# A change to a kernel

A Trainium2 kernel in raw Bass. Each change is traced through the code before it is run; then its result is given, and at the end why.

## The inputs

From the reference program:

~~~python
D_MODEL = 2048
BATCH = 1
SEQ = 256
DEPTH = 1
HEAD_DIM = 128
N_HEADS_SB = (D_MODEL // HEAD_DIM) // 2
N_HEADS_DSA = (D_MODEL // HEAD_DIM) - N_HEADS_SB
SB_WIDTH = N_HEADS_SB * HEAD_DIM
DSA_WIDTH = N_HEADS_DSA * HEAD_DIM
IDX_HEADS = 16
IDX_DIM = 64
TOPK_MAX = 256
ROPE_THETA = 500000.0
ROPE_FRACTION = 4
D_FF = 5504
CONV_WIDTH = 3
Q_BLOCK = 128
EPS = 1e-6
NEG_BIG = -1e30
COL_SIZES = (
    SB_WIDTH, SB_WIDTH, SB_WIDTH,
    DSA_WIDTH, HEAD_DIM, HEAD_DIM,
    IDX_HEADS * IDX_DIM, IDX_DIM,
    IDX_HEADS,
)
IN_COLS = sum(COL_SIZES)
SPLIT_POINTS = tuple(int(v) for v in np.cumsum(COL_SIZES)[:-1])
_first_inputs = first_inputs
_narrow_inputs = first_inputs
DEPTH_2 = 2
CHUNK = 64
A_HEADS = 6
A_DIM = A_HEADS * HEAD_DIM
B_HEADS = 6
B_Q_LORA = 512
B_KV_LORA = 256
B_NOPE = 128
B_ROPE = 64
B_V = 128
B_DIM = B_HEADS * B_V
ROPE_THETA_2 = 10000.0
C_HEADS = 4
C_QK = 64
C_V = 2 * C_QK
C_DIM = C_HEADS * C_V
REL_BUCKETS = 32
REL_MAX_DIST = 128
def setup_inputs(seed=0):
    out = dict(first_inputs(seed))
    for name, value in second_inputs(seed + 1).items():
        if name != "x":
            out[name + "_2"] = value
    return out
def setup_inputs(seed=0):
    import zlib
    import numpy as np
    out = dict(_drawn_inputs(seed))
    spreads = {}
    factors = {'norm_g_2': 8.0,
     'b_forget_2': 4.833,
     'mla_q_norm_g_2': 8.0,
     'w_uq_2': 4.701,
     'mla_kv_norm_g_2': 8.0,
     'w_ukv_2': 3.452,
     'lambda_q1_2': 8.0,
     'lambda_k1_2': 8.0,
     'lambda_q2_2': 64.0,
     'lambda_k2_2': 64.0,
     'diff_subln_g_2': 8.0,
     'rel_bias_2': 2.907,
     'final_norm_g_2': 8.795}
    for name, (base, spread) in spreads.items():
        noise = np.random.default_rng([zlib.crc32(name.encode()), seed]).standard_normal(out[name].shape)
        drawn = base * np.exp(spread * noise) if base else spread * noise
        out[name] = __import__('jax').numpy.asarray(drawn.astype(out[name].dtype))
    for name, factor in factors.items():
        out[name] = (out[name] * factor).astype(out[name].dtype)
    return out
~~~

## The kernel

This version passes the check below. Parts that the changes do not touch are left out, as marked.

~~~python
from contextlib import ExitStack
import numpy as np
import concourse.bass as bass
from concourse import mybir
F32 = mybir.dt.float32
F32R = mybir.dt.float32r
I32 = mybir.dt.int32
ALU = mybir.AluOpType
ACT = mybir.ActivationFunctionType
AX = mybir.AxisListType
P = 128
T = 256
D = 2048
KT = D // P
# ... lines 15 to 20 left out
QSB, KSB, VSB, QDS, KDS, VDS, QIX, KIX, WIX = 0, 1024, 2048, 3072, 4096, 4224, 4352, 5376, 5440
TOPK = 64
DFF = 5504
FT = DFF // P
# ... lines 25 to 40 left out
GR = 1024
# ... lines 42 to 54 left out
    for off, half in ((0, 16), (16, 8)):
# ... lines 56 to 68 left out
def build_program(nc, x, c, positions, w_ada, b_ada, norm1_g, w_in, sb_norm_g, dsa_norm_g, w_out, norm2_g,
# ... lines 70 to 75 left out
    with ctx:
# ... lines 77 to 79 left out
        with nc.sbuf_tensor("SPARE", [P, 4 * D], F32) as SPARE:
# ... lines 81 to 86 left out
        BIG = sb("BIG", 2 * W2)
        RAWT = sb("RAWT", RAW * 2 * GR)
        WHI, WLO = sb("WHI", HL * GR, F32R), sb("WLO", HL * GR, F32R)
        AD = sb("AD", 5 * 1024)
        WK = sb("WK", 3072)
        KX = sb("KX", 256)
        CST = sb("CST", C_W)
# ... lines 94 to 96 left out
        SM = sb("SM", 388)
        PS = ctx.enter_context(nc.psum_tensor("PS", [P, 8, 512], F32))
        sems = {}
        def S(name):
            if name not in sems:
                sems[name] = ctx.enter_context(nc.semaphore(name))
            return sems[name]
# ... lines 104 to 106 left out
        ident = CST[:, C_ID:C_ID + P]
        ones = CST[:, C_ONE:C_ONE + P]
        HHv = HH[:, :].rearrange("p (k t) -> p k t", t=T)
        HLv = HLO[:, :].rearrange("p (k t) -> p k t", t=T)
# ... lines 111 to 113 left out
        B1 = BIG[:, 0:2 * W1].rearrange("p (h w) -> p h w", h=2)
        B2 = BIG[:, 0:2 * W2].rearrange("p (h w) -> p h w", h=2)
# ... lines 116 to 122 stand in the diff
        ST = SM[:, 128:160]
        WCOL = SM[:, 160:176]
        NMX, SUMS, RINV = SM[:, 176:180], SM[:, 180:184], SM[:, 184:188]
        NLAM = SM[:, 188:190]
        BFG = SM[:, 192:204]
        LFG = SM[:, 204:216].rearrange("p (h a) -> p h a", h=2)
# ... lines 129 to 135 left out
        def ge(eng, sem, v):
            if isinstance(v, int) and v <= 0:
                return
            eng.wait_ge(sem, v)
# ... lines 140 to 149 left out
            def add(self, name, k=1):
                self.n[name] = self.n.get(name, 0) + k
                return self.n[name]
            def at(self, name):
                return self.n.get(name, 0)
# ... lines 155 to 210 left out
        for gs in range(g):
# ... lines 212 to 219 left out
        def hi(act, gs, reg, per_slot, j, size):
            q = 2 * gs + j
            if j == 0:
                act.wait_ge(raw_in[gs % RAW], reg * per_slot + uses[gs])
            ge(act, S("mm_done"), reg * 2 + (q - 3))
            r = raw_slot(gs)[:, j * size:(j + 1) * size]
            act.activation(WHI[:, (q % HL) * GR:(q % HL) * GR + size], r, ACT.Copy).then_inc(S("hi_done"), 1)
        def lo(dve, gs, reg, j, size):
            q = 2 * gs + j
            dve.wait_ge(S("hi_done"), reg * 2 + (q + 1))
            r = raw_slot(gs)[:, j * size:(j + 1) * size]
            h = WHI[:, (q % HL) * GR:(q % HL) * GR + size]
            dve.tensor_tensor(WLO[:, (q % HL) * GR:(q % HL) * GR + size], r, h.bitcast(F32), ALU.subtract)\
               .then_inc(S("lo_done"), 1)
# ... lines 234 to 257 left out
        HEAD_BANK = (7, 5, 7, 6)
# ... lines 259 to 262 left out
        def ada_load(sp, u, kt):
# ... lines 264 to 273 left out
            src = wada_v[:, kt, v * 1024:v * 1024 + 1024] if isinstance(u, int) else \
                wada_v[:, kt, bass.ds(u * 1024, 1024)]
            sp.dma_start(ada_slot(u, kt), src).then_inc(head_in[t % 12] if ada_head(u) else ada_in[kt % 4], 16)
        def ada_landed(eng, u, kt):
            if ada_head(u):
                t = u * KT + kt
                eng.wait_ge(head_in[t % 12], 16 * (t // 12 + 1))
            else:
# ... lines 282 to 288 stand in the diff
        def ada_mac(dve, u, kt):
# ... lines 290 to 292 left out
            if kt == 0:
# ... lines 294 to 297 left out
                dve.tensor_scalar(acc, w, CS[:, 0:1], None, ALU.mult).then_inc(S("ada_mac"), 1)
            else:
                dve.wait_ge(S("ada_mac"), ada_done(u, kt))
                dve.scalar_tensor_tensor(acc, w, CS[:, kt:kt + 1], acc, ALU.mult, ALU.add)\
                   .then_inc(S("ada_mac"), 1)
        def ada_reduce(pe, u, bank=7):
            if ada_head(u):
                bank = HEAD_BANK[u]
            pe.wait_ge(S("ada_mac"), ada_done(u, KT))
# ... lines 307 to 324 left out
        def ada_out(dve, u, bank=7):
# ... lines 326 to 330 left out
            dve.tensor_tensor(MODC[:, sl], PS[:, bank, 0:8], BADA[:, sl], ALU.add).then_inc(S("ada_out"), 1)
# ... lines 332 to 338 left out
        def chunk_sp(sp, ph, it, par, n=None, ada=None):
# ... lines 340 to 381 left out
        def first_hooks(who, prep, lead=3):
# ... lines 383 to 412 left out
        def first_out(act, pc, count):
            act.wait_ge(S("mm_done"), count)
            for h in range(2):
                o = 0
                for i, (c0, n) in enumerate(pc.cols):
                    op = act.activation(B1[:, h, c0:c0 + n], PS[:, 2 * (pc.cn % 2 if pc.cn > 2 else pc.cn) + h, o:o + n],
                                        ACT.Copy)
                    o += n
# ... lines 421 to 428 stand in the diff
            if who == "sp":
# ... lines 430 to 438 stand in the diff
                (piece_pe if who == "pe" else piece_act if who == "act" else piece_dve)(eng, pc, hooks)
            for t in sorted(beside):
# ... lines 441 to 457 left out
        def piece_pe(pe, pc, after, stat=None):
# ... lines 459 to 495 left out
        def block2_input(eng, who, l, first=None, second=None, beside=None, stat=None, lat_stat=None):
# ... lines 497 to 501 left out
                def at(gi, fn):
                    hooks.setdefault(gi, []).append(fn)
# ... lines 504 to 518 left out
            if who != "sp":
                for t in sorted(beside):
                    if t >= 112:
                        for fn in beside[t]:
# ... lines 523 to 578 stand in the diff
                xs = Xv[:, h, col:col + 512]
                ps = PS[:, 4 * c + t, :]
# ... lines 581 to 599 stand in the diff
                    eng.tensor_tensor(xs, xs, tmp, ALU.add).then_inc(S("x_add"), 1)
        RSQRT_SEED = 1597463007.0
        def rsqrt(dve, r, y, t, ms, chain):
# ... lines 603 to 608 left out
            dve.scalar_tensor_tensor(r, t, 1.5, y, ALU.add, ALU.mult).then_inc(S("rm_r"), 1)
        def rms(eng, who, parts, widths, tally, chain=None):
# ... lines 611 to 640 left out
        def rms_x(eng, who, x0, tally, chain=None):
# ... lines 642 to 654 left out
        def prep_norm(eng, who, tally, chain=None, x0=None):
# ... lines 656 to 669 left out
            def go(eng, kp):
                if who == "pe":
                    ge(eng, S("h_dve"), kp - 1)
                turn_split(eng, who, kp, tally, lambda j, h: XN[:, h, (2 * kp + j) * P:(2 * kp + j + 1) * P],
                           lambda kt: SCOL[:, kt:kt + 1], lambda kt: MODC[:, kt:kt + 1],
                           (6, 4, 6, 4, 7, 6, 7, 6)[kp])
# ... lines 676 to 683 left out
            def go(eng, kp):
                if who == "pe":
                    eng.wait_ge(S("x_add"), x0 + 2 * (kp // 2 + 1))
                    if kp in (2, 3):
                        eng.wait_ge(S("h_dve"), tally.at("ts") - 1)
                if who == "act" and kp == 4:
                    eng.wait_ge(S("mm_done"), 2 * place[f"w_in_2{l}"][0])
                turn_split(eng, who, kp, tally, lambda j, h: Xv[:, h, (2 * kp + j) * P:(2 * kp + j + 1) * P],
                           scale, None, X_BANKS[kp], TAIL[:, 0:1024])
# ... lines 693 to 695 left out
            def go(eng, kt):
                if who == "dve" and kt == 1:
                    add(eng)
                for kp in range(4):
                    if kt == at[kp]:
                        prep(eng, kp)
            return go
        def late_x(who, prep, add=None):
# ... lines 704 to 709 left out
        def turn_split(eng, who, kp, tally, src, scale, bias, bank=None, ft=None, dst=None):
# ... lines 711 to 738 left out
        def input_norm(who, l, tally, chain=None):
# ... lines 740 to 784 left out
        def turn(eng, who, jobs, tally, bank=None):
# ... lines 786 to 823 left out
        def softmax_steps(eng, who, jobs, tally, chain=None, banks=None):
# ... lines 825 to 901 left out
        def softmax_heads(eng, who, jobs, tally, chain=None, beside=None):
# ... lines 903 to 1014 left out
        def gate_row_in(sp, z, c, dst):
            row = gate_dram[z].ap().rearrange("(c k) p -> c (k p)", c=2)[c:c + 1, :]
            sp.dma_start(dst, row.broadcast_to((P, 1024))).then_inc(S("gr_row"), 16)
        UPN = 22
        def run_up(eng, who, prep, stat=None):
# ... lines 1020 to 1064 left out
        def b1(h, col, n=P):
            return B1[:, h, col:col + n]
# ... lines 1067 to 1087 stand in the diff
                          start=True, stop=True)
                mm = pe.matmul(PS[:, SB_Z[hp] + a, T:384], b1(1, KSB + h * P), b1(1, QSB + h * P), start=True, stop=True)
# ... lines 1090 to 1114 stand in the diff
            mm.then_inc(S("sb_o"), 1)
        def sb_z_dve(dve, hp):
            dve.wait_ge(S("sb_z"), hp + 1)
            mask = CST[:, C_SBM:C_SBM + 384].unsqueeze(1).broadcast_to((P, 2, 384))
            dve.scalar_tensor_tensor(pair_view(SBZ[hp]), PS[:, SB_Z[hp]:SB_Z[hp] + 2, 0:384], SBS, mask, ALU.mult,
# ... lines 1120 to 1164 stand in the diff
                op.then_inc(S("ds_turned"), 1)
        def ds_norm(eng, who, tally, chain=None):
            if who == "act":
                eng.wait_ge(S("sm_o_out"), 8)
            rms(eng, who, [(B1[:, h, QDS:QDS + 1024], B1[:, h, QIX:QIX + 1024]) for h in range(2)], [1024] * 2,
                tally, chain)
        def ds_scale(dve):
# ... lines 1172 to 1216 stand in the diff
        M8 = TR0[:, 0:16]
        IXG = [(0, list(range(0, 8))), (0, list(range(8, 16)))] + [(1, list(range(4 * i, 4 * i + 4))) for i in range(4)]
# ... lines 1219 to 1221 left out
        def ix_pe(pe, gi):
# ... lines 1223 to 1230 left out
            mm.then_inc(S("ix_mm"), 1)
# ... lines 1232 to 1289 left out
        TURN_AT = [30, 31, 32, 33, 34, 48, 49, 50, 51, 52, 54, 55, 66, 67, 73, 74, 80, 81]
# ... lines 1291 to 1318 left out
        def block1_beside(eng, who, tally, chain=None):
            todo = {}
            def at(t, fn):
                todo.setdefault(t, []).append(fn)
# ... lines 1323 to 1340 left out
            if dve:
# ... lines 1342 to 1348 stand in the diff
                    at(t, lambda e, u=u: reduce1(e, u))
                elif dve:
# ... lines 1351 to 1356 stand in the diff
                        at(57 + 3 * i + off, lambda e, i=i, z=z: steps[z](i))
            return todo
        def merged1(kt):
# ... lines 1360 to 1381 stand in the diff
                            op = eng.activation(dst, pb[:, j], ACT.Copy, scale=sc)
# ... lines 1383 to 1413 stand in the diff
        MA = [WK[:, 2304:2688], WK[:, 2688:3072]]
        QR = WK[:, 2304:3072].rearrange("p (h w) -> p h w", h=2)
        CT = WK[:, 2304:2560].rearrange("p (h x) -> p h x", h=2)
        SUBC = SM[:, 190:192]
        LAM0 = [0.8 - 0.6 * float(np.exp(-0.3 * l)) for l in range(2)]
        def b2(h, col, n=P):
# ... lines 1420 to 1422 left out
                def go(pe, b):
                    ge(pe, S("fx_mask"), m)
                    row = [LFG[:, h, i:i + 1].broadcast_to((P, P)) for h in range(2)]
                    pe.matmul(PS[:, 7, 0:T], row[0], CST[:, C_TRI:C_TRI + T], start=True, stop=False)
                    pe.matmul(PS[:, 7, P:T], row[1], CST[:, C_TRI:C_TRI + P], start=False, stop=True)\
                      .then_inc(S("fx_cum"), 1)
                return go
            def pre_dve(i, m):
                def go(dve, b):
                    dve.wait_ge(S("fx_cum"), m + 1)
                    for hf in range(2):
                        ck = PS[:, 7, 0:P] if hf == 0 else PS[:, 7, 0:T]
                        caus = CST[:, C_CAUS + P:C_CAUS + T] if hf == 0 else CST[:, C_CAUS:C_CAUS + T]
                        op = dve.scalar_tensor_tensor(blk(MA[b], hf), ck, CUMQ[:, hf, i:i + 1], caus,
                                                      ALU.subtract, ALU.subtract, reverse1=True)
                    op.then_inc(S("fx_mask"), 1)
                    dve.wait_ge(S("fx_mask"), m + 1)
# ... lines 1440 to 1455 left out
                def go(eng, o, h, r, m):
                    if s == 0:
                        return eng.tensor_scalar(CT[:, h, :], o, r, None, ALU.mult)
                    if h == 0:
                        eng.wait_ge(S("sm_o_out"), m)
                    return eng.scalar_tensor_tensor(b2(h, CQ + i * P), o, r, CT[:, h, :], ALU.mult, ALU.add)
# ... lines 1462 to 1503 left out
        def block2_beside(eng, who, l, tally, chain=None):
            todo = {}
            def at(t, fn):
                todo.setdefault(t, []).append(fn)
# ... lines 1508 to 1569 left out
        def block2_tail(eng, who, l, tally, chain=None):
            def go(e, kt):
                if who == "act" and kt == 1 or who == "dve" and kt == 2:
                    e.wait_ge(S("sm_o_out"), tally.at("sm"))
                    diff_norm(e, who, l, tally, chain)
                for k in range(2):
                    if kt == (4 if who == "pe" else 7) + k:
                        if who == "pe" and k == 0:
                            e.wait_ge(S("dn_out"), l + 1)
                        turn(e, who, [merged2_turns(l)[6 + k]], tally, 7)
# ... lines 1580 to 1611 left out
        def latent_norm(eng, part, l, tally, chain=None):
# ... lines 1613 to 1631 left out
        def diff_norm(eng, who, l, tally, chain=None):
# ... lines 1633 to 1648 left out
        def _(sp):
# ... lines 1650 to 1698 left out
            for u in (2, 3):
                for kt in range(KT):
# ... lines 1701 to 1704 left out
                        head_sp(sp, 6 + (kt - 9) // 2)
# ... lines 1706 to 1721 stand in the diff
            for half in range(2):
                gate_row_in(sp, 1, half, GROW2[half])
# ... lines 1724 to 1730 left out
            kout(sp, "sp", "w_down", w_down[0], FT, None, ty)
# ... lines 1732 to 1738 stand in the diff
                h, o = i // 2, (i % 2) * 1024
# ... lines 1740 to 1743 left out
        def _(act):
# ... lines 1745 to 1747 left out
            act.activation(TR0[:, 32:48], TR0[:, 0:16], ACT.Exp, scale=-1.0).then_inc(S("c_exp"), 1)
# ... lines 1749 to 1755 left out
            act.activation(TR0[0:1, 24:28], TR0[0:1, 144:148], ACT.Exp).then_inc(S("lam_exp"), 1)
# ... lines 1757 to 1767 left out
            for q in range(16, 24):
                head_hi(act, q)
# ... lines 1770 to 1778 stand in the diff
            run_up(act, "act", prep_turn("act", None, None, ty))
            prep = prep_x("act", 0, None, ty)
            kout(act, "act", "w_down", w_down[0], FT, ffn_src, ty,
                 wait=lambda e, kt: e.wait_ge(S("ff_out"), kt // 2 + 1), beside=early_x("act", 0, prep, None))
            for l in range(2):
                block2_input(act, "act", l, first=late_x("act", prep), second=input_norm("act", l, ty, chain),
                             beside=block2_beside(act, "act", l, ty))
                turned(act, ty)
                prep = prep_x("act", 1, None, ty)
                kout(act, "act", f"w_out_2{l}", w_out_2[l], 16, merged2, ty, beside=early_x("act", 1, prep, None) if l == 0
                     else lambda e, kt: rms_x_squares(e, 24, 0, xn_junk) if kt == 8 else None,
                     early=block2_tail(act, "act", l, ty), wait=lambda e, kt: turned(e, ty) if kt == 12 else None)
            rms_x(act, "act", 24, ty, chain)
        @block.vector
        def _(dve):
# ... lines 1794 to 1884 left out
            for kp in range(4, 8):
# ... lines 1886 to 1906 stand in the diff
# ... lines 1907 to 1913 left out
            kout(dve, "dve", "w_down", w_down[0], FT, ffn_src, ty,
                 beside=early_x("dve", 0, prep, lambda e: kout_add(e, "dve", "w_down", FT, 0, ty, True, GROW2)))
# ... lines 1916 to 1981 left out
        def _(pe):
# ... lines 1983 to 2007 left out
            pe.wait_ge(S("ada_out"), 2)
# ... lines 2009 to 2017 left out
            pe.wait_ge(S("ada_out"), 3)
            prep(pe, 4)
            ada_reduce(pe, 3)
            pe.wait_ge(S("ada_out"), 4)
            prep(pe, 5)
            for q in range(12, 24):
                head_pe(pe, q)
# ... lines 2025 to 2039 stand in the diff
# ... lines 2040 to 2069 left out
~~~

## The check

Each version is built for the chip and then run in the instruction-level simulator with its race detector on. The run must end, and the outputs must be finite and agree with the reference within bounds. A version can fail by a data race, a semaphore race, a deadlock, NaN or inf, wrong values, a read of memory that it has not written, or a refusal by the build. The simulator fills memory that was never written with NaN and refuses most reads of bytes that still belong to an earlier tile.

## Change 1, to the kernel above

~~~diff
--- before.py
+++ after.py
@@ -116,7 +116,7 @@
         ACTF = BIG[:, 0:FT * T].rearrange("p (k t) -> p k t", t=T)
         TAIL = BIG[:, FT * T:2 * W2]
         TAIL1 = BIG[:, 2 * W1:2 * W2]
-        GROW = TAIL[:, 0:2048]
+        GROW1 = [B1[:, c, QDS:QDS + 1024] for c in range(2)]
         CS = SM[:, 0:16]
         TRIG = SM[:, 16:112].rearrange("p (f h i) -> p f h i", f=2, h=2)
         SCOL = SM[:, 112:128]
@@ -282,7 +282,7 @@
                 eng.wait_ge(ada_in[kt % 4], (u - 4) * 64 + 16 * (kt // 4 + 1))
         def ada_acc(u):
             if isinstance(u, int) and u == 8:
-                return SPARE[:, 2 * D + 3072:2 * D + 4096]
+                return TAIL1[:, 1024:2048]
             if isinstance(u, int) and u in (5, 7):
                 return B1[:, 0, VSB:VSB + 1024] if u == 5 else TAIL1[:, 0:1024]
             return WK[:, 2048:3072] if isinstance(u, int) and u in (1, 3) else ACC
@@ -421,8 +421,20 @@
                 op.then_inc(S("ev_act" if h == 0 else "ev_dve"), 1)
         def head_out(act, c):
             first_out(act, first_pieces[c], 16 + 4 * c)
-        MAC_AT = [None] * 6 + list(range(24, 37)) + [37, 39, 41, 43, 45, 47] + [49, 52, 55] + \
-            sorted(list(range(57, 88)) + [60, 66, 72, 78, 84])
+        MAC_AT = list(range(14, 24)) + [24, 25, 27, 28, 29, 31, 32, 33, 35, 36] + [37, 39, 41, 43, 45, 47] + \
+            [49, 52, 54, 56] + sorted(list(range(57, 88)) + [59, 63, 67, 71, 75, 79, 83, 86])
+        IN_MACS = len(MAC_AT)
+        MAC_OUT = [1, 2, 3] + list(range(8, 32))
+        assert IN_MACS + len(MAC_OUT) == 6 * KT
+        def load_after(m):
+            return 11 if m < 4 else max(12, MAC_AT[m - 4] // 2 + 3)
+        def loads_out(i):
+            at = [3] * 4 + [min(t + 7, 31) for t in MAC_OUT[:-4]]
+            return [IN_MACS + k for k, t in enumerate(at) if t == i]
+        def head_mac(dve, q):
+            for m, t in enumerate(MAC_AT):
+                if t == q:
+                    ada_mac(dve, *mac_of(m))
         def mac_of(m):
             return 4 + m // KT, m % KT
         def block1_input(eng, who, beside):
@@ -430,9 +442,12 @@
                 for pc in first_pieces[3:]:
                     for s in range(4):
                         slot_sp(eng, pc, pc.g0 + s, s)
-                        for m, t in enumerate(MAC_AT):
-                            if t is not None and t // 2 == pc.g0 + s:
+                        for m in range(IN_MACS):
+                            if load_after(m) == pc.g0 + s:
                                 ada_load(eng, *mac_of(m))
+                for m in range(IN_MACS):
+                    if load_after(m) > 43:
+                        ada_load(eng, *mac_of(m))
                 return
             for pc in first_pieces[3:]:
                 hooks = {gi: beside.get(8 * pc.cn + gi, ()) for gi in range(8)}
@@ -523,56 +538,98 @@
                             fn()
             if who == "act":
                 piece_out(eng, who, pieces[l][-1])
-        def kout(eng, who, name, w, kts, src, tally, ada=None, ring=8, wait=None, beside=None, second=None,
-                 early=None, order=None):
+        def kout(eng, who, name, w, kts, src, tally, macs=None, ring=8, wait=None, beside=None, second=None,
+                 early=None, order=None, ahead=()):
             g0 = place[name][0]
             st0 = tally.at("st")
-            tally.add("st", 2 * kts)
+            tally.add("st", kts if order else 2 * kts)
+            def weight_hi(i):
+                hi(eng, (2 * g0 + i) // 2, 0, 4, i % 2, GR)
+            def weight_lo(i):
+                lo(eng, (2 * g0 + i) // 2, 0, i % 2, GR)
             for i in range(2 * kts):
                 c, n = divmod(i, kts)
                 kt = order[n] if order and c == 0 else n
                 q = 2 * g0 + i
                 gs, j = divmod(q, 2)
-                r = ring + i % 4
+                r = kt if order else ring + i % 4
+                split = not order or c == 0
                 if who == "sp":
                     if j == 0:
                         ge(eng, S("lo_done"), 2 * (gs - 3))
                     eng.dma_start(raw_slot(gs)[:, j * GR:(j + 1) * GR],
                                   w[kt * P:(kt + 1) * P, c * GR:(c + 1) * GR]).then_inc(raw_in[gs % RAW], 16)
                 elif who == "act":
-                    if wait:
-                        wait(eng, kt)
-                    ge(eng, S("mm_done"), max(q - 3, 2 * g0 - 2))
-                    eng.activation(HHv[:, r, :], src(kt), ACT.Copy).then_inc(S("st_hi"), 1)
-                    hi(eng, gs, 0, 4, j, GR)
+                    if split:
+                        if wait:
+                            wait(eng, kt)
+                        ge(eng, S("mm_done"), max(q - 3, 2 * g0 - 2))
+                        eng.activation(HHv[:, r, :], src(kt), ACT.Copy).then_inc(S("st_hi"), 1)
+                    if i not in ahead:
+                        weight_hi(i)
                 elif who == "dve":
-                    eng.wait_ge(S("st_hi"), st0 + i + 1)
-                    eng.tensor_tensor(HLv[:, r, :], src(kt), HHv[:, r, :].bitcast(F32), ALU.subtract)\
-                       .then_inc(S("st_lo"), 1)
-                    lo(eng, gs, 0, j, GR)
+                    if split:
+                        eng.wait_ge(S("st_hi"), st0 + i + 1)
+                        eng.tensor_tensor(HLv[:, r, :], src(kt), HHv[:, r, :].bitcast(F32), ALU.subtract)\
+                           .then_inc(S("st_lo"), 1)
+                    if i not in ahead:
+                        weight_lo(i)
                 else:
                     if i == kts and second:
                         second(eng)
-                    eng.wait_ge(S("st_lo"), st0 + i + 1)
+                    if split:
+                        eng.wait_ge(S("st_lo"), st0 + i + 1)
                     parts = []
                     for n2 in range(2):
                         o = (q % HL) * GR + n2 * 512
                         for h in range(2):
                             parts.append((2 * n2 + h, PS[:, 4 * c + 2 * n2 + h, :], HHv[:, r, h * P:(h + 1) * P],
                                           HLv[:, r, h * P:(h + 1) * P], WHI[:, o:o + 512], WLO[:, o:o + 512]))
-                    three_terms(eng, parts, q + 1, q + 1, n == 0, n == kts - 1)
-                if ada is not None:
-                    u, k = ada + i // KT, i % KT
+                    if c == 1 and n == kts - 2:
+                        before_last = parts
+                    elif c == 1 and n == kts - 1:
+                        last_two(eng, q - 1, (before_last, parts))
+                    else:
+                        three_terms(eng, parts, q + 1, q + 1, n == 0, n == kts - 1)
+                if macs:
                     if who == "sp":
-                        ada_load(eng, u, k)
+                        for m in loads_out(i):
+                            ada_load(eng, *mac_of(m))
                     elif who == "dve":
-                        ada_mac(eng, u, k)
+                        for k, t in enumerate(macs):
+                            if t == i:
+                                ada_mac(eng, *mac_of(IN_MACS + k))
                 if beside and c == 1:
                     beside(eng, kt)
                 if early and c == 0:
-                    early(eng, n)
-        def kout_add(eng, who, name, kts, c, tally, gated, gate_row=None):
+                    if ahead and n == 7:
+                        early(eng, n, {"act": weight_hi, "dve": weight_lo}.get(who))
+                    else:
+                        early(eng, n)
+        def last_two(pe, q, parts):
+            def terms(k, t, last):
+                bank, o, lh, ll, wh, wl = parts[k][t]
+                pe.matmul(o, lh, wh, start=False, stop=False)
+                pe.matmul(o, ll, wh, start=False, stop=False)
+                return pe.matmul(o, lh, wl, start=False, stop=last)
+            for pair in range(2):
+                for k in range(2):
+                    if pair == 0:
+                        pe.wait_ge(S("hi_done"), q + k + 1)
+                        pe.wait_ge(S("lo_done"), q + k + 1)
+                    for t in (2 * pair, 2 * pair + 1):
+                        mm = terms(k, t, k == 1)
+                        if k == 1 and t < 3:
+                            mm.then_inc(S("tile_done"), 1)
+                    if pair == 1:
+                        mm.then_inc(S("mm_done"), 1)
+        def kout_add(eng, who, name, kts, c, tally, gated, gate_row=None, rows=64):
             q_end = 2 * place[name][0] + (c + 1) * kts
+            def product_done(t):
+                if c == 1 and t < 3:
+                    eng.wait_ge(S("tile_done"), tally.add("td"))
+                else:
+                    eng.wait_ge(S("mm_done"), q_end)
             for t in range(4):
                 i, n2, h = 4 * c + t, t // 2, t % 2
                 col = c * 1024 + n2 * 512
@@ -581,19 +638,16 @@
                 k = tally.add("add")
                 if not gated:
                     if who == "dve":
-                        eng.wait_ge(S("mm_done"), q_end)
+                        product_done(t)
                         eng.tensor_tensor(xs, ps, xs, ALU.add).then_inc(S("x_add"), 1)
                     continue
                 tmp = WK[:, (i % 4) * 512:(i % 4 + 1) * 512]
                 if who == "dve":
-                    eng.wait_ge(S("mm_done"), q_end)
+                    product_done(t)
                     if i >= 4:
                         eng.wait_ge(S("x_add"), k - 4)
-                    if gate_row:
-                        eng.wait_ge(S("gr_row"), 64)
-                    else:
-                        eng.wait_ge(S("gr_row"), 32)
-                    row = gate_row[c][:, n2 * 512:(n2 + 1) * 512] if gate_row else GROW[:, col:col + 512]
+                    eng.wait_ge(S("gr_row"), rows)
+                    row = gate_row[c][:, n2 * 512:(n2 + 1) * 512]
                     eng.tensor_tensor(tmp, ps, row, ALU.mult).then_inc(S("x_gated"), 1)
                 elif who == "pool":
                     eng.wait_ge(S("x_gated"), tally.add("gated"))
@@ -1067,21 +1121,21 @@
         def pair_view(t):
             return t.rearrange("p (a n) -> p a n", a=2)
         HF, LF = SPARE[:, 0:2 * D], SPARE[:, 2 * D:4 * D]
-        SBZ = [HF[:, 768 * i:768 * (i + 1)] for i in range(4)]
-        SBE = [LF[:, 768 * i:768 * (i + 1)] for i in range(4)]
-        SBP = [HF[:, 3072:3840], LF[:, 3072:3840]]
-        SBL = [WK[:, 768 * i:768 * (i + 1)] for i in range(2)]
+        SBZ = [WK[:, 768 * i:768 * (i + 1)] for i in range(4)]
+        SBE = [t[:, 768 * i:768 * (i + 1)] for t in (HF, LF) for i in range(2)]
         SBS = float(HD) ** -0.5
-        SB_Z, SB_S = (4, 0, 4, 0), (6, 2, 0, 4)
+        SB_Z, SB_S = (4, 6, 0, 2), (4, 6, 4, 6)
         def sb_z_pe(pe, hp):
             if hp == 0:
+                pe.wait_ge(S("t1_out"), len(TURN_AT))
                 pe.wait_ge(S("sm_lg"), 16)
                 pe.wait_ge(S("sm_pt_out"), 8)
             elif hp == 1:
+                pe.wait_ge(S("sm_o_out"), 8)
+                pe.wait_ge(S("ada_out"), 8)
+            elif hp == 2:
                 pe.wait_ge(S("ev_act"), WEV1)
                 pe.wait_ge(S("ev_dve"), WEV1)
-            else:
-                pe.wait_ge(S("sb_zm"), hp - 1)
             for a in range(2):
                 h = 2 * hp + a
                 pe.matmul(PS[:, SB_Z[hp] + a, 0:T], b1(0, KSB + h * P), B1[:, 0:2, QSB + h * P:QSB + (h + 1) * P],
@@ -1090,25 +1144,23 @@
             mm.then_inc(S("sb_z"), 1)
         def sb_suffix_pe(pe, hp):
             pe.wait_ge(S("sb_sp"), hp + 1)
-            if hp == 0:
-                pe.wait_ge(S("sm_o_out"), 8)
-                pe.wait_ge(S("ada_out"), 8)
-            elif hp == 2:
-                pe.wait_ge(S("sb_zm"), 4)
-            elif hp == 3:
-                pe.wait_ge(S("ds_turned"), 4)
+            if hp < 2:
+                pe.wait_ge(S("ds_turned"), 2 * hp + 2)
+            else:
+                pe.wait_ge(S("sb_arg"), hp - 1)
             for a in range(2):
                 o = PS[:, SB_S[hp] + a, :]
-                sp_ = SBP[hp % 2][:, 384 * a:384 * (a + 1)]
+                sp_ = SBE[hp][:, 384 * a:384 * (a + 1)]
                 pe.matmul(o[:, 0:384], CST[:, C_U:C_U + P], sp_, start=True, stop=False)
                 mm = pe.matmul(o[:, P:T], ones, sp_[:, T:384], start=False, stop=True)
             mm.then_inc(S("sb_suf"), 1)
         def sb_o_pe(pe, hp):
             pe.wait_ge(S("sb_w"), hp + 1)
+            pe.wait_ge(S("sb_arg"), 3 + hp // 2)
             for a in range(2):
                 h = 2 * hp + a
-                w = [SBL[hp % 2][:, 384 * a + P * i:384 * a + P * (i + 1)] for i in range(3)]
-                o = PS[:, SB_S[hp], T * a:T * (a + 1)]
+                w = [SBZ[hp][:, 384 * a + P * i:384 * a + P * (i + 1)] for i in range(3)]
+                o = PS[:, 4 + hp, T * a:T * (a + 1)]
                 pe.matmul(o[:, 0:P], w[0], b1(0, VSB + h * P), start=True, stop=True)
                 pe.matmul(o[:, P:T], w[1], b1(0, VSB + h * P), start=True, stop=False)
                 mm = pe.matmul(o[:, P:T], w[2], b1(1, VSB + h * P), start=False, stop=True)
@@ -1120,45 +1172,38 @@
                                      ALU.add).then_inc(S("sb_zm"), 1)
         def sb_soft_dve(dve, hp):
             dve.wait_ge(S("sb_l"), hp + 1)
-            ge(dve, S("sb_suf"), hp - 1)
-            dve.scalar_tensor_tensor(SBP[hp % 2], SBZ[hp], 0.0, SBE[hp], ALU.max, ALU.add).then_inc(S("sb_sp"), 1)
+            dve.scalar_tensor_tensor(SBE[hp], SBZ[hp], 0.0, SBE[hp], ALU.max, ALU.add).then_inc(S("sb_sp"), 1)
         def sb_arg_dve(dve, hp):
             dve.wait_ge(S("sb_suf"), hp + 1)
-            ge(dve, S("sb_o"), hp - 1)
-            dve.tensor_tensor(pair_view(SBL[hp % 2]), pair_view(SBZ[hp]), PS[:, SB_S[hp]:SB_S[hp] + 2, 0:384],
+            dve.tensor_tensor(pair_view(SBZ[hp]), pair_view(SBZ[hp]), PS[:, SB_S[hp]:SB_S[hp] + 2, 0:384],
                               ALU.subtract).then_inc(S("sb_arg"), 1)
         def sb_out_dve(dve, hp):
             dve.wait_ge(S("sb_o"), hp + 1)
             dve.tensor_copy(tiles(B1, QSB + 2 * hp * P, P, 2),
-                            PS[:, SB_S[hp], :].rearrange("p (a h x) -> p a h x", a=2, h=2))\
-               .then_inc(S("sb_out"), 1)
-        def sb_act(act):
-            for hp in range(4):
-                act.wait_ge(S("sb_zm"), hp + 1)
-                act.activation(SBE[hp], SBZ[hp], ACT.Abs).then_inc(S("sb_abs"), 1)
-                act.wait_ge(S("sb_abs"), hp + 1)
-                act.activation(SBE[hp], SBE[hp], ACT.Exp, scale=-1.0).then_inc(S("sb_exp"), 1)
-            for hp in range(4):
-                act.wait_ge(S("sb_exp"), hp + 1)
-                act.activation(SBE[hp], SBE[hp], ACT.Ln, bias=1.0).then_inc(S("sb_l"), 1)
-            for hp in range(4):
-                act.wait_ge(S("sb_arg"), hp + 1)
-                act.activation(SBL[hp % 2], SBL[hp % 2], ACT.Exp).then_inc(S("sb_w"), 1)
+                            PS[:, 4 + hp, :].rearrange("p (a h x) -> p a h x", a=2, h=2)).then_inc(S("sb_out"), 1)
+        def sb_exp_act(act, hp):
+            act.wait_ge(S("sb_zm"), hp + 1)
+            act.activation(SBE[hp], SBZ[hp], ACT.Abs).then_inc(S("sb_abs"), 1)
+            act.wait_ge(S("sb_abs"), hp + 1)
+            act.activation(SBE[hp], SBE[hp], ACT.Exp, scale=-1.0).then_inc(S("sb_exp"), 1)
+        def sb_ln_act(act, hp):
+            act.wait_ge(S("sb_exp"), hp + 1)
+            act.activation(SBE[hp], SBE[hp], ACT.Ln, bias=1.0).then_inc(S("sb_l"), 1)
+        def sb_w_act(act, hp):
+            act.wait_ge(S("sb_arg"), hp + 1)
+            act.activation(SBZ[hp], SBZ[hp], ACT.Exp).then_inc(S("sb_w"), 1)
         def ds_turn(eng, who, k):
             col = QDS + 2 * k * P
             if who == "pe":
-                pe = eng
-                if k == 0:
-                    pe.wait_ge(S("ds_norm"), 2)
-                    pe.wait_ge(S("sb_zm"), 3)
-                ge(pe, S("ds_turned"), k - 1)
+                eng.wait_ge(S("ds_norm"), 2)
+                eng.wait_ge(S("sb_zm"), 1 + k // 2)
                 for j in range(2):
                     for h in range(2):
-                        mm = pe.transpose(PS[:, 4 + k % 2, (2 * j + h) * P:(2 * j + h + 1) * P], b1(h, col + j * P), ident)
+                        mm = eng.transpose(PS[:, 4 + k, (2 * j + h) * P:(2 * j + h + 1) * P], b1(h, col + j * P), ident)
                 mm.then_inc(S("ds_full"), 1)
             else:
                 eng.wait_ge(S("ds_full"), k + 1)
-                pb = PS[:, 4 + k % 2, :].rearrange("p (j h x) -> p j h x", j=2, h=2)
+                pb = PS[:, 4 + k, :].rearrange("p (j h x) -> p j h x", j=2, h=2)
                 for j in range(2):
                     op = eng.tensor_scalar(tiles(B1, QIX + 2 * k * P, P, 2)[:, j], pb[:, j],
                                            PV[:, V_DS + 2 * k + j:V_DS + 2 * k + j + 1], None, ALU.mult)
@@ -1172,45 +1217,25 @@
             for h in range(2):
                 dve.tensor_scalar(b1(h, QDS, 1024), b1(h, QDS, 1024), ST[:, 24 + h:25 + h], None, ALU.mult)\
                    .then_inc(S("ds_norm"), 1)
-        def stick_breaking(eng, who, tally, chain=None):
+        def stick_breaking_start(eng, who, tally):
             if who == "act":
+                for hp in range(2):
+                    sb_exp_act(eng, hp)
+            elif who == "pe":
                 ds_norm(eng, who, tally)
-                sb_act(eng)
-            elif who == "pe":
                 for hp in range(4):
                     sb_z_pe(eng, hp)
-                ds_norm(eng, who, tally)
-                for k in range(2):
+                for k in range(4):
                     ds_turn(eng, who, k)
-                sb_suffix_pe(eng, 0)
-                sb_suffix_pe(eng, 1)
-                for k in range(2, 4):
-                    ds_turn(eng, who, k)
-                sb_suffix_pe(eng, 2)
-                sb_suffix_pe(eng, 3)
-                for hp in range(4):
-                    sb_o_pe(eng, hp)
+                eng.wait_ge(S("sb_zm"), 4)
             else:
                 sb_z_dve(eng, 0)
                 sb_z_dve(eng, 1)
-                ds_norm(eng, who, tally, chain)
                 sb_z_dve(eng, 2)
+                ds_turn(eng, who, 0)
                 sb_z_dve(eng, 3)
-                ds_scale(eng)
-                for k in range(2):
+                for k in range(1, 4):
                     ds_turn(eng, who, k)
-                sb_soft_dve(eng, 0)
-                sb_soft_dve(eng, 1)
-                for k in range(2, 4):
-                    ds_turn(eng, who, k)
-                sb_arg_dve(eng, 0)
-                sb_soft_dve(eng, 2)
-                sb_arg_dve(eng, 1)
-                sb_soft_dve(eng, 3)
-                sb_arg_dve(eng, 2)
-                sb_arg_dve(eng, 3)
-                for hp in range(4):
-                    sb_out_dve(eng, hp)
         RL = TAIL1[:, 0:2048].rearrange("p (r n) -> p r n", r=2)
         SC = TAIL1[:, 2150:2534]
         MD, SCW = WK[:, 2304:2688], WK[:, 2688:3072]
@@ -1342,7 +1367,7 @@
                 for k in range(10):
                     at(51 + max(k - 1, 0), lambda e, k=k: topk_step(e, chain, k))
                 for m, t in enumerate(MAC_AT):
-                    if t is not None:
+                    if t > 23:
                         at(t, lambda e, m=m: ada_mac(e, *mac_of(m)))
             for u, t in REDUCE_AT.items():
                 if pe:
@@ -1351,6 +1376,10 @@
                     at(t + 3, lambda e, u=u: ada_out(e, u))
             steps = softmax_steps(eng, who, dsa_jobs(), tally, chain, banks=(4, 5, 6))
             offs = {"pe": (0, 4, 7), "dve": (3, 5, 10), "act": (4, 7, None)}[who]
+            if act:
+                at(88, lambda e: ds_norm(e, who, tally))
+            elif dve:
+                at(89, lambda e: (ds_norm(e, who, tally, chain), ds_scale(e)))
             for i in range(8):
                 for z, off in enumerate(offs):
                     if off is not None:
@@ -1360,22 +1389,19 @@
             return B1[:, :, KSB + kt * P:KSB + (kt + 1) * P] if kt < 8 else \
                 B1[:, :, QIX + (kt - 8) * P:QIX + (kt - 7) * P]
         W_OUT_ORDER = list(range(8, 16)) + list(range(8))
-        def sb_tail(eng, who, tally, chain=None):
+        def stick_breaking_rest(eng, who, tally, chain=None):
             def parts():
                 return [(B1[:, h, QSB:QSB + 1024], B1[:, h, KSB:KSB + 1024]) for h in range(2)]
-            def jobs(k):
+            def norm_turn(k):
                 col = QSB + 2 * k * P
-                b = (5, 6, 7, 5)[k]
                 if who == "pe":
-                    if k == 3:
-                        eng.wait_ge(S("m1_act"), 1)
                     for j in range(2):
                         for h in range(2):
-                            mm = eng.transpose(PS[:, b, (2 * j + h) * P:(2 * j + h + 1) * P], b1(h, col + j * P), ident)
+                            mm = eng.transpose(PS[:, 4 + k, (2 * j + h) * P:(2 * j + h + 1) * P], b1(h, col + j * P), ident)
                     mm.then_inc(S("m1_full"), 1)
                 elif who == ("act" if k % 2 == 0 else "dve"):
                     eng.wait_ge(S("m1_full"), k + 1)
-                    pb = PS[:, b, :].rearrange("p (j h x) -> p j h x", j=2, h=2)
+                    pb = PS[:, 4 + k, :].rearrange("p (j h x) -> p j h x", j=2, h=2)
                     for j in range(2):
                         dst, sc = tiles(B1, KSB + 2 * k * P, P, 2)[:, j], PV[:, V_SB + 2 * k + j:V_SB + 2 * k + j + 1]
                         if who == "act":
@@ -1383,31 +1409,63 @@
                         else:
                             op = eng.tensor_scalar(dst, pb[:, j], sc, None, ALU.mult)
                     op.then_inc(S("m1_act" if who == "act" else "m1_dve"), 1)
-            def go(e, i):
-                if who == "act" and i == 1:
-                    e.wait_ge(S("sb_out"), 4)
-                    rms(e, who, parts(), [1024] * 2, tally, chain)
-                elif who == "dve" and i == 2:
-                    rms(e, who, parts(), [1024] * 2, tally, chain)
-                    e.tensor_scalar(b1(1, QSB, 1024), b1(1, QSB, 1024), ST[:, 25:26], None, ALU.mult)\
-                     .then_inc(S("on_dve"), 1)
-                elif who == "act" and i == 3:
-                    e.wait_ge(S("rm_r"), tally.at("rm"))
-                    e.activation(b1(0, QSB, 1024), b1(0, QSB, 1024), ACT.Copy, scale=ST[:, 24:25])\
-                     .then_inc(S("on_act"), 1)
-                elif who == "pe" and i in (4, 5):
-                    if i == 4:
-                        rms(e, who, parts(), [1024] * 2, tally, chain)
-                        e.wait_ge(S("on_act"), 1)
-                        e.wait_ge(S("on_dve"), 1)
-                    for k in range(2 * i - 8, 2 * i - 6):
-                        jobs(k)
-                elif who != "pe" and i in (6, 7):
-                    for k in range(2 * i - 12, 2 * i - 10):
-                        jobs(k)
-                    if i == 7:
-                        e.wait_ge(S("m1_act"), 2)
-                        e.wait_ge(S("m1_dve"), 2)
+            def pe_go(i):
+                if i in (3, 4):
+                    for hp in (2 * i - 6, 2 * i - 5):
+                        sb_suffix_pe(eng, hp)
+                elif i == 5:
+                    for hp in range(4):
+                        sb_o_pe(eng, hp)
+                elif i == 7:
+                    rms(eng, who, parts(), [1024] * 2, tally, chain)
+                    eng.wait_ge(S("on_act"), 1)
+                    eng.wait_ge(S("on_dve"), 1)
+                    for k in range(4):
+                        norm_turn(k)
+            def act_go(i, weight):
+                if i in (1, 2):
+                    sb_exp_act(eng, i + 1)
+                elif i == 3:
+                    for hp in range(4):
+                        sb_ln_act(eng, hp)
+                elif i == 5:
+                    for hp in range(4):
+                        sb_w_act(eng, hp)
+                elif i == 7:
+                    eng.wait_ge(S("sb_out"), 4)
+                    rms(eng, who, parts(), [1024] * 2, tally, chain)
+                    weight(8)
+                    weight(9)
+                    eng.wait_ge(S("rm_r"), tally.at("rm"))
+                    eng.activation(b1(0, QSB, 1024), b1(0, QSB, 1024), ACT.Copy, scale=ST[:, 24:25])\
+                       .then_inc(S("on_act"), 1)
+                    for k in range(4):
+                        norm_turn(k)
+                    eng.wait_ge(S("m1_act"), 2)
+                    eng.wait_ge(S("m1_dve"), 2)
+            def dve_go(i, weight):
+                if i == 3:
+                    for hp in range(4):
+                        sb_soft_dve(eng, hp)
+                elif i in (4, 5):
+                    for hp in (2 * i - 8, 2 * i - 7):
+                        sb_arg_dve(eng, hp)
+                elif i == 6:
+                    for hp in range(4):
+                        sb_out_dve(eng, hp)
+                elif i == 7:
+                    rms(eng, who, parts(), [1024] * 2, tally, chain)
+                    eng.tensor_scalar(b1(1, QSB, 1024), b1(1, QSB, 1024), ST[:, 25:26], None, ALU.mult)\
+                       .then_inc(S("on_dve"), 1)
+                    weight(8)
+                    weight(9)
+                    for k in range(4):
+                        norm_turn(k)
+            def go(e, i, weight=None):
+                if who == "pe":
+                    pe_go(i)
+                else:
+                    (act_go if who == "act" else dve_go)(i, weight)
             return go
         ROOT = float(HD) ** 0.5
         BSC = float(128 + 64) ** -0.5
@@ -1706,16 +1764,18 @@
                     if u == 2 and kt == 8:
                         sp.wait_ge(S("rel_t"), 1)
                         sp.dma_start(rel_dram.ap(), WK[0:4, 1024:1024 + REL]).then_inc(S("rel_w"), 16)
+            for m in range(4):
+                ada_load(sp, *mac_of(m))
             for i in (10, 11):
                 head_sp(sp, i)
-            for m in range(MAC_AT.count(None)):
-                ada_load(sp, *mac_of(m))
             block1_input(sp, "sp", None)
             gate_row_out(sp, "sp", 0)
-            sp.wait_ge(S("ada_red"), 8)
-            for half in range(2):
-                gate_row_in(sp, 0, half, GROW[:, half * 1024:(half + 1) * 1024])
-            kout(sp, "sp", "w_out", w_out[0], 16, None, ty, ada=8, order=W_OUT_ORDER)
+            def gate1_in(sp, i):
+                if i == 7:
+                    sp.wait_ge(S("ds_full"), 4)
+                    for half in range(2):
+                        gate_row_in(sp, 0, half, GROW1[half])
+            kout(sp, "sp", "w_out", w_out[0], 16, None, ty, macs=MAC_OUT, order=W_OUT_ORDER, early=gate1_in)
             run_up(sp, "sp", None)
             sp.wait_ge(S("ada_red"), 12)
             gate_row_out(sp, "sp", 1)
@@ -1732,7 +1792,7 @@
             for l in range(2):
                 block2_input(sp, "sp", l)
                 kout(sp, "sp", f"w_out_2{l}", w_out_2[l], 16, None, ty)
-            sp.wait_ge(S("st_hi"), 32 + 2 * FT + 32 + 17)
+            sp.wait_ge(S("st_hi"), 16 + 2 * FT + 32 + 17)
             sp.dma_start(WK[:, 0:D], final_norm_g_2.rearrange("(a n) -> a n", a=1).broadcast_to((P, D)))\
               .then_inc(S("fin_in"), 16)
             for i in range(4):
@@ -1770,9 +1830,9 @@
                 if q in (18, 22):
                     head_out(act, (q - 18) // 4)
             block1_input(act, "act", block1_beside(act, "act", ty))
-            stick_breaking(act, "act", ty)
-            kout(act, "act", "w_out", w_out[0], 16, merged1_src, ty, ring=0, order=W_OUT_ORDER,
-                 early=sb_tail(act, "act", ty), wait=lambda e, kt: e.wait_ge(S("ds_turned"), (kt - 8) // 2 + 1) if kt > 7 else None,
+            stick_breaking_start(act, "act", ty)
+            kout(act, "act", "w_out", w_out[0], 16, merged1_src, ty, order=W_OUT_ORDER, ahead=(8, 9),
+                 early=stick_breaking_rest(act, "act", ty), wait=lambda e, kt: e.wait_ge(S("ds_turned"), (kt - 8) // 2 + 1) if kt > 7 else None,
                  beside=lambda e, kt: rms_x_squares(e, 0, 0, b1_junk) if kt == 8 else None)
             prep_norm(act, "act", ty, chain, x0=0)
             act.wait_ge(S("scol"), 3)
@@ -1886,21 +1946,21 @@
                 prep(dve, kp)
                 if kp > 5:
                     head_lo(dve, kp + 8)
+                    head_mac(dve, kp + 8)
             for q in range(16, 24):
                 head_lo(dve, q)
-                if q - 16 < MAC_AT.count(None):
-                    ada_mac(dve, *mac_of(q - 16))
+                head_mac(dve, q)
             dve.wait_ge(S("rel_w"), 16)
             block1_input(dve, "dve", block1_beside(dve, "dve", ty, chain))
-            stick_breaking(dve, "dve", ty, chain)
+            stick_breaking_start(dve, "dve", ty)
             def add_out(e, kt):
                 if kt == 1:
-                    kout_add(e, "dve", "w_out", 16, 0, ty, True)
+                    kout_add(e, "dve", "w_out", 16, 0, ty, True, GROW1, 32)
                 if kt == 6:
                     ada_out(e, 8, 1)
-            kout(dve, "dve", "w_out", w_out[0], 16, merged1_src, ty, ada=8, ring=0, beside=add_out, order=W_OUT_ORDER,
-                 early=sb_tail(dve, "dve", ty, chain))
-            kout_add(dve, "dve", "w_out", 16, 1, ty, True)
+            kout(dve, "dve", "w_out", w_out[0], 16, merged1_src, ty, macs=MAC_OUT, beside=add_out, order=W_OUT_ORDER,
+                 ahead=(8, 9), early=stick_breaking_rest(dve, "dve", ty, chain))
+            kout_add(dve, "dve", "w_out", 16, 1, ty, True, GROW1, 32)
             ada_out(dve, 9, 2)
             dve.wait_ge(S("ada_out"), 10)
             dve.scalar_tensor_tensor(SCOL, MODC[:, 64:80], 1.0, PV[:, V_N2:V_N2 + 16], ALU.add, ALU.mult)\
@@ -2025,15 +2085,13 @@
                 if q < 14:
                     prep(pe, q - 6)
             block1_input(pe, "pe", block1_beside(pe, "pe", ty))
-            ge(pe, S("t1_out"), len(TURN_AT))
-            stick_breaking(pe, "pe", ty)
-            pe.wait_ge(S("sb_out"), 3)
+            stick_breaking_start(pe, "pe", ty)
             def reduce_8(e, kt):
                 if kt == 4:
                     e.wait_ge(S("x_gated"), 4)
                     ada_reduce(e, 8, 1)
-            kout(pe, "pe", "w_out", w_out[0], 16, None, ty, ring=0, beside=reduce_8, order=W_OUT_ORDER,
-                 early=sb_tail(pe, "pe", ty), second=lambda e: e.wait_ge(S("sb_out"), 4))
+            kout(pe, "pe", "w_out", w_out[0], 16, None, ty, beside=reduce_8, order=W_OUT_ORDER,
+                 early=stick_breaking_rest(pe, "pe", ty))
             ada_reduce(pe, 9, 2)
             pe.wait_ge(S("ada_out"), 10)
             prep_norm(pe, "pe", ty)
~~~

### Trace

1. Hunks in order.
 - GROW (TAIL) becomes GROW1, at B1 columns QDS..QDS+1023, h=0 and 1.
 - `ada_acc(8)` moves from SPARE to TAIL1[1024:2048].
 - MAC_AT is rescheduled; MAC_OUT, `load_after`, `loads_out` and `head_mac` are new.
 - `kout`: with `order`, tiles are staged once in HHv/HLv slot kt. New are `ahead`, `last_two` and semaphore `tile_done`. `kout_add` takes `rows`.
 - Stick-breaking: SBZ in WK[0:3072], SBE in HF/LF[0:1536], new PSUM banks, work spread over w_out's first eight steps.
 - `ds_norm`/`ds_scale` for act and dve move to beside steps 88/89.
 - SP: four ada loads before head slots 10, 11; gate row loaded at i=7; `st_hi` total 16+....
 - Callers drop `ring=0`, `second` and the `t1_out`/`sb_out` waits.

2. Counts. MAC_AT has 10+10+6+4+39 = 69 entries; MAC_OUT has 3+24 = 27. 69+27 = 96 = 6*KT, so the assert holds. `loads_out` has 4+23 = 27 entries.

3. Can the ada loads deadlock SP? Loads 0..3 come early; loads 4..9 all fall on slot 12. `lo_done` 2*(12-3)=18 is the weight wait, met after unit 17. Mac 4 runs at unit 18 after `head_lo(18)`. If load 8 waits for mac 4 to free its slot, load 4 is already issued. Middle: load m sits at MAC_AT[m-4]//2+3, whose weight wait needs units below MAC_AT[m-4] only. In w_out, macs 69..72 run at i=1,2,3,8 with loads at SP i=3, whose slot needs only older units. Load k later sits at mac step +3 at most: mac 76 at i=12 loads at i=15, and slot i=14 needs lo for i<=7. No cycle. The waits inside `ada_load` are left out.

4. Accumulators. u=8 is m=64..79. Macs 64..68 run at t=84,85,86,86,87 in TAIL1[1024:2048], formerly GROW's bytes and RL's second half. RL belongs to the indexer; the top-k steps start at 51. u=7 already used TAIL1[0:1024] over steps 71..83. The last u=8 mac is MAC_OUT[10]=15, and `reduce_8` comes at c=1, kt=4. Does another tile live there at 84? The softmax buffers are left out; no printed line puts one there. u=9 starts at i=16 in ACC. ACC for u=4 starts at unit 14; PE has issued `ada_reduce(pe, 3)` and prep 5 by then, and `prep(dve, kp)` depends on those. Every later u ends no later than before (u=6 at 70, formerly 73), so the PE reduces wait no longer.

5. GROW1 overwrite. QDS is last read by the DS transposes; SP holds `sp.wait_ge(S("ds_full"), 4)`. The copies go to QIX, and merged1 reads KSB and QIX, so the transfer hits dead bytes. The removed `ada_red` 8 wait protected TAIL bytes shared with u=7; GROW1 does not share them. `gr_row` reaches 32 from two DMAs, matching `rows=32`; w_down's default 64 matches four. `b1_junk` is left out; whether it touches QDS cannot be read, and the change does not alter it.

6. Stick-breaking entry. Banks for hp 0..3 are 4/5, 6/7, 0/1, 2/3. hp0 waits `t1_out`, `sm_lg` 16, `sm_pt_out` 8; hp1 waits `sm_o_out` 8 and `ada_out` 8; hp2 waits both evacuations. SBZ[3] = WK[2304:3072] covers MD and SCW. Can a softmax still read them? DVE writes after `sb_z`, which follows `sm_lg` 16. A last PV matmul reading WK precedes the sb_z matmuls on PE, and the Trainium skill's TensorE page states that matmuls complete in program order. Closed for PE readers.

7. `ds_norm` at 88/89. Act waits `sm_o_out` 8; the DVE output step for job 7 is 57+21+10 = 88, before DVE's own step 89, and PE's is 85. DVE's rms then waits on act. No loop. PE's rms body is left out.

8. DS turns use bank 4+k. k=0,1 wait `sb_zm` 1, k=2,3 wait 2: exactly the DVE reads of those banks. DVE order is z0, z1, z2, turn0, z3, turn1..3; PE issues z0..z3 first, so every producer precedes. PE's `eng.wait_ge(S("sb_zm"), 4)` frees banks 0..3 before w_out's c=0. Closed.

9. Suffix banks 4/5, 6/7, 4/5, 6/7. hp0 waits `ds_turned` 2, hp1 4, hp2 `sb_arg` 1, hp3 `sb_arg` 2. Outputs go to bank 4+hp: hp0,1 wait `sb_arg` 3 (hp2's read of 4/5 done), hp2,3 wait 4. This meets the bank-collision rule of the PSUM page of the Trainium skill. norm_turn reuses 4..7 after `on_act`, which follows `sb_out` 4.

10. Early schedule, i=1..7. Act runs exp for hp2,3 at 1,2 and ln at 3; DVE soft at 3; PE suffix 0,1 at 3; DVE arg 0,1 at 4; PE suffix 2,3 at 4; DVE arg 2,3 at 5; act exp and PE output at 5; DVE copy at 6; norm at 7. Each waiting engine has already issued its staging for that i, which PE needs first. At i=7, `weight(8)` needs SP slot g0+4, whose `lo_done` wait covers i=0,1, and SP's `ds_full` 4 was met before w_out on PE. hi(8), hi(9) need units i=4 and i=5 done: met. No cycle.

11. Staging overlap. Suppose HF/LF alias HH/HLO. SBE covers tiles 0..5; the first eight staged tiles are 8..15 at column 2048 up. Tiles 0..7 are staged from i=8, after act passed `sb_out` 4, past all SBE reads. Units 86, 87 of the input product may still read tiles when i=0 stages, but act waits `ds_turned` 1, which follows those PE matmuls. c=1 rereads slots kt, all staged. `st` adds 16, and the final wait 16+2*FT+32+17 agrees.

12. Same-slot writes. sb_soft writes SBE in place after `sb_l`. sb_arg writes SBZ after `sb_suf`, hence after act's Abs. PE reads SBZ after `sb_w`. WK tmp in `kout_add` comes at c=1, after all that.

13. `last_two`. Called with q-1: k=0 waits hi_done q, k=1 waits q+1, matching three_terms. Pair 0 finishes t=0,1 with `tile_done`; in pair 1, k=0 ends with `mm_done`, k=1 gives `tile_done` at t=2 and `mm_done` at t=3. No instruction increments twice. Per kout 3 increments, and `tally.add("td")` consumes 3. DVE reads bank 4 only after its last matmul, while PE writes other banks. hi(q) needs only mm_done q-3, so holding the q-1 increment blocks nothing.

14. Removed `second` wait `sb_out` 4: c=1 writes banks 4..7. PE has by then passed st_lo for i>=8, which act issues after `m1_act` 2 and `m1_dve` 2. Closed.

15. Weighing. No printed line gives a fault. The riskiest new accesses are the GROW1 DMA into QDS, closed by the `ds_full` 4 wait, and u=8 in TAIL1 at steps 84..87, which rests on left-out softmax buffers. If something fails, a data race there or through `b1_junk` is likeliest. The forecast is a pass.

Verdict before the run: it passes the check (chance of passing: 72 in 100).

### Result

The version passed the check. It also gave the right result on a Trainium2 chip.

## Why change 1 passed

A near version failed with a data race:

~~~text
PsumBankConflict: PSUM bank conflict (core 0): DVE READ(PS) and the earlier PE WRITE(PS) both use PSUM bank 7, partitions 0-31, and nothing orders them: the earlier instruction is PE instruction #1433 and engine DVE is only synchronized with PE instructions through #1425.
Prior Instruction I-11247 :  PE Matmult out=[dt.float32@PS_set+3840:[[4096, 128], [1, 128]]] in=[dt.float32@BIG_set+5840:[[13452, 128], [1, 128]], dt.float32@BIG_set+6864:[[13452, 128], [1, 128]]] start_tensor_calc=True stop_tensor_calc=True tile_size=(128, 128) tile_position=(0, 0)  update:S[sb_z]++1
[cut]
~~~

From that version to this one:

~~~diff
--- before.py
+++ after.py
@@ -1133,4 +1133,5 @@
             elif hp == 1:
                 pe.wait_ge(S("sm_o_out"), 8)
+                pe.wait_ge(S("ada_out"), 8)
             elif hp == 2:
                 pe.wait_ge(S("ev_act"), WEV1)
~~~

The easiest place to break was the new bank for the second head pair. `SB_Z, SB_S = (4, 6, 0, 2), (4, 6, 4, 6)` makes `sb_z_pe` with hp=1 write PSUM banks 6 and 7. `ada_out(dve, u, bank=7)` reads `PS[:, bank, 0:8]`, by default bank 7, on DVE. In this version hp==1 holds `pe.wait_ge(S("ada_out"), 8)`: units u=0..7 have been read out before PE writes.

The near version differs only by lacking that line. Its message names PE instruction #1433, I-11247, writing at `PS_set+3840`: 3840 - 7*512 = 256, so bank 7 from column T. The inputs differ by 1024, which is `KSB - QSB`, and the update is `sb_z`: this fits `PS[:, SB_Z[hp] + a, T:384]` with hp=1, a=1. The DVE reader is unnamed, but the one added line waits only for `ada_out` increments, so the read is `ada_out` of u=7 or one that DVE issues before it.

The rule is in the message and on the PSUM page: two engines on one bank and quadrant need an order. The kernel before had old hp=0 in `sb_suffix_pe` write banks 6 and 7, and its `ada_out` 8 wait stood there. This change removes that wait and puts it where bank 7 is now first written.

The trace in hindsight. The forecast was right, with the deciding risk only half closed. Step 6 lists "`ada_out` 8" among the hp1 waits but never says that it orders the DVE read of bank 7; step 15 calls GROW1 and u=8 the riskiest instead.

Step 4 is false in "u=6 at 70": m=47 is entry 17, counted from 0, of the sorted tail, value 71. Its conclusion stands, 71 being below 73. Step 14 names the wrong engine in "st_lo for i>=8, which act issues": DVE increments `st_lo`, after waiting for `st_hi`, which act issues after the `m1_act` 2 and `m1_dve` 2 waits. Its conclusion stands through that chain.

Steps 3, 4, 5, 7 and 11 rested partly on left-out lines: `ada_load` waits, softmax buffers, `b1_junk`, the rms body, and the HF/LF aliasing. The pass settles the step 4 and step 5 doubts for the checker; the chip result was also right.

To carry over. When a rewrite moves matmul outputs to other PSUM banks, find each engine that still reads those banks and check that the wait for its last read now stands before the first new write, not where the old write was.
